# A change to a kernel

A Trainium2 kernel in raw Bass. Each change is traced through the code before it is run; then its result is given, and at the end why.

## The inputs

From the reference program:

~~~python
D_MODEL = 2048
BATCH = 1
SEQ = 256
DEPTH = 1
CHUNK = 64
Q_BLOCK = 128
N_MIXERS = 3
RMS_EPS = 1e-6
SB_HEADS = 16
SB_HEAD_DIM = D_MODEL // SB_HEADS
HG_HEADS = 16
HG_KEY_DIM = D_MODEL // HG_HEADS
HG_VAL_DIM = D_MODEL // HG_HEADS
HG_WIDTH = HG_HEADS * HG_KEY_DIM
MLA_HEADS = 16
MLA_NOPE = 128
MLA_ROPE = 64
MLA_V = 128
MLA_Q_RANK = 768
MLA_KV_RANK = 512
ROPE_THETA = 10000.0
D_FF = 4 * D_MODEL
N_META = 16
POOL_WIDTH = D_MODEL
POOL_WINDOWS = (2, 4, 8, 16)
N_POOL_GROUPS = len(POOL_WINDOWS)
POOL_GROUP = POOL_WIDTH // N_POOL_GROUPS
CONV_WIDTH = D_MODEL
CONV_K = 3
N_BRANCHES = 2
FFN_HIDDEN = ((8 * D_MODEL // 3 + 255) // 256) * 256
IN_PROJ_WIDTH = POOL_WIDTH + 3 * CONV_WIDTH + N_BRANCHES * D_MODEL
EPS = 1e-6
_drawn_inputs = setup_inputs
def setup_inputs(seed=0):
    out = dict(first_inputs(seed))
    for name, value in second_inputs(seed + 1).items():
        if name != "x":
            out[name + "_2"] = value
    return out
def setup_inputs(seed=0):
    import zlib
    import numpy as np
    out = dict(_drawn_inputs(seed))
    spreads = {}
    factors = {'norm_mix': 2.962,
     'norm_mix_g_2': 2.971,
     'b_gate_2': 8.0,
     'pool_scale_2': 31.704,
     'norm_ffn_g_2': 15.14,
     'norm_final_g_2': 7.751,
     'norm_mlp': 3.129}
    for name, (base, spread) in spreads.items():
        noise = np.random.default_rng([zlib.crc32(name.encode()), seed]).standard_normal(out[name].shape)
        drawn = base * np.exp(spread * noise) if base else spread * noise
        out[name] = __import__('jax').numpy.asarray(drawn.astype(out[name].dtype))
    for name, factor in factors.items():
        out[name] = (out[name] * factor).astype(out[name].dtype)
    return out
~~~

## The kernel

This version passes the check below. Parts that the changes do not touch are left out, as marked.

~~~python
from contextlib import ExitStack
import concourse.bass as bass
from concourse import mybir
ALU = mybir.AluOpType
ACT = mybir.ActivationFunctionType
F32 = mybir.dt.float32
F32R = mybir.dt.float32r
P = 128
D = 2048
NT = D // P
T = 256
MT = T // P
M = 16
TW = M + T
HD = 128
HEADS = D // HD
GH = 4
KT = 4
PW = 512
JT = PW // P
CH = D // (KT * P)
D_FF = 4 * D
FFN = 5632
WINDOWS = (2, 4, 8, 16)
EPS = 1e-6
QK_SCALE = HD ** -0.5
RAW = 4
UK = 2
UNITS = KT // UK
SPLIT = 4
AHEAD = SPLIT
PIECES = NT // UK
X_PARTS = ((0, 1), (1, 2), (2, 3), (3, 4), (4, 6), (6, 8))
KINDS = {
# ... lines 35 to 60 left out
TWO_PARTS = dict(act=1, mid=1)
FOUR = ("add", "relu2", "res2", "resb", "ga", "gb", "gbr", "co", "gate", "up")
PER_RUN = UNITS * UK * JT
RUNS = ((15, 15, 18, 16), (16, 15, 15, 18))
WIDE = dict([(f"u{g}", (M + 1 - w) // 2 * 2) for g, w in enumerate(WINDOWS)] + [("gc", M - 2), ("vv", M - 2)])
NORM_AT = (2, 3, 5)
NORM_CHUNK = 2
H_TURNS = ((0, 0), (0, 1), (0, 2), (1, 0))
NAMES = ("chunk", "full", "act", "low", "pool", "mid", "sq")
class Panel:
    def __init__(self, kind, weight, row0, col, chunks=CH, tile0=0, src=None, needs=None, pairs=0):
        self.kind, self.weight, self.row0, self.col = kind, weight, row0, col
        self.chunks, self.tile0, self.src, self.needs = chunks, tile0, src, needs
        self.pairs = pairs
    def counts(self):
        more = TWO_PARTS if self.pairs else {}
        return {k: KINDS[self.kind].get(k, 0) + more.get(k, 0) for k in NAMES}
ATTN = Panel("attn", None, 0, None)
class Stage:
    def __init__(self, name, iters, panels, index=None, norm=None, order=None, attn=None):
        self.name, self.iters, self.panels, self.norm = name, iters, panels, norm
        self.order = order or [(k, c) for k, p in enumerate(panels) for c in range(p.chunks)]
        self.attn = attn
        self.index = index or (lambda i, k: i * len(panels) + k)
def attn_steps(st, q):
    if st.attn is None:
        return []
    steps = [(g, st.attn + q - (8 * g + 4)) for g in range(HEADS // GH)]
    return [(g, s) for g, s in steps if 0 <= s <= 8]
def attn_over(st, q):
    return st.attn is None or st.attn + q - (8 * (HEADS // GH - 1) + 4) > 8
class Counts:
    def __init__(self):
        self.n = {k: 0 for k in NAMES}
        self.i, self.per = None, None
    def at(self, name, more=0):
        v = self.n[name] + more
        return v if self.i is None else self.i * self.per[name] + v
    def enter(self, stage, i):
        self.i = i
        self.start = dict(self.n)
        self.per = {k: 0 for k in NAMES}
        for p in stage.panels:
            self.per["chunk"] += p.chunks
            for k, v in p.counts().items():
                self.per[k] += v
    def leave(self, stage):
        self.i = None
        for k in NAMES:
            assert self.n[k] == self.start[k] + self.per[k], (stage.name, k)
            self.n[k] = self.start[k] + stage.iters * self.per[k]
    def event(self, kind):
        for k, v in KINDS[kind].items():
            self.n[k] += v
    def closed(self, panel):
        for k, v in panel.counts().items():
            self.n[k] += v
# ... lines 118 to 121 left out
    def add(name, iters, panels, makes=None, norm=None, index=None):
        assert norm is None or iters == 1
        stages.append(Stage(name, iters, panels, index, norm))
        made = []
        for i in range(iters):
            for p in panels:
                c.n["chunk"] += p.chunks
                c.closed(p)
                if makes and p.kind in makes:
                    made.append(c.n["low"])
        ready[name] = made
        return made
# ... lines 134 to 163 left out
    def loop2(name, kind, weight, col0, src, needs=None, pairs=0, **kw):
        add(name, 2, [Panel(kind, weight, 0, lambda i, h=h: col0 + i * 2 * PW + h * PW, src=src, needs=needs,
                            pairs=pairs) for h in range(2)], (kind,), **kw)
# ... lines 167 to 176 left out
    def gate_up(name, d, n, j0=0, norm=None, pairs=(0, 0)):
        return add(name, n, [Panel("gate", "w_gate_up", 0, lambda i: (d + i) * PW, src="B", needs="wo2", pairs=pairs[0]),
                             Panel("up", "w_gate_up", 0, lambda i: FFN + (d + i) * PW, src="B", needs="wo2",
                                   pairs=pairs[1])],
                   ("up",), norm=norm, index=lambda i, k: i + j0)
# ... lines 182 to 195 left out
def build(nc, x, meta, norm_mix, norm_mlp, final_norm, w_qkv, w_o1, w1, w2, norm_mix_2, w_in, b_gate,
# ... lines 197 to 201 left out
    with ExitStack() as ctx:
        top = [(nc.sbuf_base + 63) // 64 * 64]
        arena_bytes = 0
        def place(name, shape, dt=F32, at=None):
            size = 4
            for s in shape[1:]:
                size *= s
            size = (size + 31) // 32 * 32
            off = top[0] if at is None else at
            if at is None:
                top[0] += size
            return nc.alloc_sbuf_tensor_at(name, shape, dt, offset=off), off
        def sem(name):
            return ctx.enter_context(nc.semaphore(name))
        raw, _ = place("raw", [P, RAW, KT, PW])
        whi, _ = place("whi", [P, SPLIT, UK, PW], F32R)
        wlo, _ = place("wlo", [P, SPLIT, UK, PW], F32R)
        a_buf, a_off = place("a_buf", [P, 2, NT, TW], F32R)
        c_buf, _ = place("c_buf", [P, 2, NT, T], F32R, at=a_off + 64)
        d_buf, _ = place("d_buf", [P, 2, NT, T], F32R, at=a_off)
        top[0] += 64
        b_buf, b_off = place("b_buf", [P, 2, NT, T], F32R)
        a_hi, a_lo, b_hi, b_lo = a_buf[:, 0], a_buf[:, 1], b_buf[:, 0], b_buf[:, 1]
        c_hi, c_lo, d_hi, d_lo = c_buf[:, 0], c_buf[:, 1], d_buf[:, 0], d_buf[:, 1]
        h, _ = place("h", [P, NT, T])
        full, _ = place("full", [P, JT, T])
        U, u_off = place("U", [P, JT, TW])
        S1, s1_off = place("S1", [P, JT, TW])
        S2, s2_off = place("S2", [P, JT, TW])
        acc, _ = place("acc", [P, JT, T])
        rr, _ = place("rr", [P, TW])
        rr1, _ = place("rr1", [P, T])
        ms, _ = place("ms", [P, 2, TW])
        msum = rr[:, 0:M]
        meta_f = rr1[:].rearrange("p (t n) -> p t n", n=M)
        vec, _ = place("vec", [P, 176])
        ident, _ = place("ident", [P, P])
        ones, _ = place("ones", [P, P])
        negtri, _ = place("negtri", [P, P], F32R)
        negone, _ = place("negone", [P, P], F32R)
        stat, _ = place("stat", [P, 24])
        sq = stat[:, 8:16].rearrange("p (m g) -> p m g", m=MT)
        tok_ms, tok_root, tok_r = stat[:, 16:18], stat[:, 18:20], stat[:, 20:22]
        region = top[0]
        za, _ = place("za", [P, NT, T])
        G, _ = place("G", [P, NT, TW])
        at = region
        k_hi, _ = place("k_hi", [P, JT, T], F32R, at=at)
        k_lo, _ = place("k_lo", [P, JT, T], F32R, at=at + 4096)
        v_hi, _ = place("v_hi", [P, MT, PW], F32R, at=at + 8192)
        v_lo, _ = place("v_lo", [P, MT, PW], F32R, at=at + 12288)
        t1, _ = place("t1", [P, GH, 3 * P], at=at + 16384)
        pp, p_off = place("pp", [P, 2, GH, 3 * P], F32R, at=at + 22528)
        p_hi, p_lo = pp[:, 0], pp[:, 1]
        t2, _ = place("t2", [P, GH, 3 * P], at=u_off)
        top[0] = max(top[0], p_off + 2 * 4 * GH * 3 * P)
        acc2 = S1[:, :, 0:T]
        sqt = S2[:, :, 0:T]
        x_tok, _ = place("x_tok", [P, MT, D], at=region)
        meta_tok, _ = place("meta_tok", [M, D], at=region + 16384)
        x_sq, _ = place("x_sq", [P, MT, D], at=b_off)
        gm, _ = place("gm", [NT, P], at=region + 24576 + 1536)
        gv, _ = place("gv", [96, 2, P], at=region + 24576)
        tri32, _ = place("tri32", [P, P], at=region + 24576 + 1024)
        y_tok, _ = place("y_tok", [P, MT, D], at=region)
        g_rows, _ = place("g_rows", [P, D], at=region + 16384)
        y_sq = S2[:, :, 0:T].rearrange("p (m t) n -> p m t n", m=MT)
        y_last = full[:].rearrange("p (m t) n -> p m (t n)", m=MT)
        arena_bytes = top[0] - nc.sbuf_base
        ctx.enter_context(nc.sbuf_tensor("arena", [P, arena_bytes // 4], F32))
        ps = ctx.enter_context(nc.psum_tensor("ps", [P, 8, 512], F32))
        V_MIX, V_MLP, V_FIN1, V_MIX2, V_FFN2, V_PS = (NT * i for i in range(6))
        V_BG, V_CV, V_END = 6 * NT, 8 * NT, 11 * NT
        raw_landed = [sem(f"raw_landed{s}") for s in range(RAW)]
        w_hi = sem("w_hi")
        w_lo = sem("w_lo")
# ... lines 278 to 343 left out
        block = ctx.enter_context(nc.Block())
        def cast(ap):
            return ap.bitcast(F32)
        def gain(v0, j):
            return vec[:, bass.ds(v0 + j * JT, JT)].unsqueeze(2).to_broadcast([P, JT, T])
        def rows(r, n):
            return r.unsqueeze(1).to_broadcast([P, JT, n])
        def tiles(buf, j, lo=0, n=T):
            return buf[:, bass.ds(j * JT, JT), lo:lo + n]
        def narrow(half):
            return ps[:, 4 * half:4 * half + 2, :].rearrange("p b (t n) -> p (b t) n", t=2)
        def paired(half, part):
            return ps[:, 4 * half:4 * half + 4, part * T:(part + 1) * T]
        def wide(half, lo):
            return ps[:, 4 * half:4 * half + 4, lo:TW]
        def x_bank(i):
            return ps[:, (2, 3, 6, 7)[i % 4], :].rearrange("p (t n) -> p t n", t=UK)
        def x_part(i):
            return next(n for n, (a, b) in enumerate(X_PARTS) if a <= i < b)
        def x_full_at(i):
            return full[:, UK * (i % 2):UK * (i % 2) + UK, :]
        def run(eng, counts, body, behind=None):
            for st in stages:
                if st.iters == 1:
                    body(st, 0)
                else:
                    with eng.Fori(0, st.iters) as i:
                        counts.enter(st, i)
                        body(st, i)
                    counts.leave(st)
                if behind and behind[0] == st.name:
                    behind[1]()
        @block.sync
        def _(sp):
            cnt = Counts()
            def load_x(j):
                cols = slice(X_PARTS[j][0] * UK * P, X_PARTS[j][1] * UK * P)
                sp.dma_start(x_tok[:, :, cols], x[0, :, cols].rearrange("(m p) n -> p m n", p=P)
                             ).then_inc(x_landed[j], 16)
            def load_halves(n):
                rows0 = dram["w_qkv"][n * KT * P:(n + 1) * KT * P, 0:PW].rearrange("(t p) n -> p t n", p=P)
                sp.dma_start(raw[:, n, 0:UK, :], rows0[:, 0:UK, :]).then_inc(raw_first[n], 16)
                if n == 0:
                    load_x(1)
                    load_x(2)
                sp.dma_start(raw[:, n, UK:KT, :], rows0[:, UK:KT, :]).then_inc(raw_landed[n], 16)
            def load_vectors():
                for v, r0 in ((norm_mix[0], V_MIX), (norm_mlp[0], V_MLP), (final_norm, V_FIN1), (norm_mix_2, V_MIX2), (norm_ffn_2, V_FFN2),
                              (pool_scale, V_PS)):
                    sp.dma_start(gv[r0:r0 + NT, 0, :], v.rearrange("(t p) -> t p", p=P)).then_inc(vec_landed, 16)
                sp.dma_start(gv[0:2 * NT, 1, :], b_gate.rearrange("(t p) -> t p", p=P)).then_inc(vec_landed, 16)
                sp.dma_start(gv[2 * NT:5 * NT, 1, :], conv_w.rearrange("k (t p) -> (k t) p", p=P)
                             ).then_inc(vec_landed, 16)
                sp.dma_start(meta_tok[:], meta).then_inc(meta_landed, 16)
            load_x(0)
            def body(st, i):
                for k, c in st.order:
# ... lines 401 to 411 left out
                    if st.iters > 1 or n >= RAW:
                        sp.wait_ge(w_lo, cnt.at("chunk", 1 - RAW) * UNITS)
                    if st.name == "dn_2" and k == 0 and c == 0:
                        sp.dma_start(g_rows[:], norm_final_2.unsqueeze(0).to_broadcast([P, D])).then_inc(g_landed, 16)
                    r = p.row0 + c * KT * P
                    sp.dma_start(raw[:, n % RAW],
                                 src[r:r + KT * P, bass.ds(p.col(i), PW)].rearrange("(t p) n -> p t n", p=P)
                                 ).then_inc(raw_landed[n % RAW], 16)
                    cnt.n["chunk"] += 1
            def loops():
                for st in stages:
                    if st.iters == 1:
                        body(st, 0)
                    else:
                        with sp.Fori(0, st.iters) as i:
                            cnt.i = i
                            start = cnt.n["chunk"]
                            cnt.per = {"chunk": sum(p.chunks for p in st.panels)}
                            body(st, i)
                        cnt.i = None
                        cnt.n["chunk"] = start + st.iters * cnt.per["chunk"]
# ... lines 433 to 437 left out
            sp.wait_ge(stored, 16 * 3 * MT)
        def unit_of(n, u):
            return (n * UNITS + u) % SPLIT
        def landed_count(cnt, ahead):
            n = cnt.n["chunk"] + ahead
            base = 16 * (n // RAW + 1)
            if cnt.i is None:
                return base
            assert cnt.per["chunk"] % RAW == 0
            return cnt.i * (16 * cnt.per["chunk"] // RAW) + base
        @block.scalar
        def _(act):
            cnt = Counts()
            act.dma_start(gm[:], norm_mix[0].rearrange("(t p) -> t p", p=P)).then_inc(mix_landed, 16)
            def split_hi(ahead=AHEAD // UNITS):
                n = cnt.n["chunk"] + ahead
                if n >= n_chunks:
                    return
                act.wait_ge(raw_landed[n % RAW], landed_count(cnt, ahead))
                for u in range(UNITS):
                    if cnt.i is not None or n * UNITS + u >= SPLIT:
                        act.wait_ge(w_used, cnt.at("chunk", ahead) * UNITS + (u + 1 - SPLIT))
                    act.activation(whi[:, unit_of(n, u)], raw[:, n % RAW, u * UK:(u + 1) * UK, :],
                                   ACT.Copy).then_inc(w_hi, 1)
            def split_unit(n):
                if n % UNITS == 0 and n < UNITS * CH:
                    act.wait_ge(raw_first[n // UNITS], 16)
                else:
                    act.wait_ge(raw_landed[n // UNITS % RAW], 16 * (n // UNITS // RAW + 1))
                if n >= SPLIT:
                    act.wait_ge(w_used, n + 1 - SPLIT)
                act.activation(whi[:, n % SPLIT], raw[:, n // UNITS % RAW, n % UNITS * UK:(n % UNITS + 1) * UK, :],
                               ACT.Copy).then_inc(w_hi, 1)
            def piece_hi(i):
                act.wait_ge(x_full, i + 1)
                act.activation(a_hi[:, i * UK:(i + 1) * UK, M:TW], x_full_at(i), ACT.Copy).then_inc(x_hi, 1)
            def piece_out(i):
                act.activation(h[:, i * UK:(i + 1) * UK, :], x_bank(i), ACT.Copy).then_inc(x_out, 1)
            def first_panel():
                split_unit(0)
                act.wait_ge(x_full, 1)
                piece_out(0)
                split_unit(1)
                piece_hi(1)
                piece_out(1)
                split_unit(2)
                for i in range(2, PIECES):
                    piece_hi(i)
                    piece_out(i)
                    split_unit(i + 1)
                    if i in (5, 6):
                        token_squares(i - 5)
                split_unit(PIECES + 1)
                act.wait_ge(ms_ready, 1)
                act.activation(stat[:, 4:6], stat[:, 2:4], ACT.Sqrt).then_inc(root_ready, 1)
                for i in range(PIECES, PIECES + 2):
                    split_unit(i + 2)
            def token_squares(m):
                for part in x_landed:
                    act.wait_ge(part, 16)
                act.activation(x_sq[:, m, :], x_tok[:, m, :], ACT.Square,
                               accum_out=stat[:, m:m + 1]).then_inc(ssq_ready, 1)
            def cross_out(p, half):
                if p.pairs:
                    act.wait_ge(w_used, cnt.at("chunk") * UNITS)
                    act.wait_ge(full_ready, cnt.at("full"))
                    act.wait_ge(low_done, cnt.at("low"))
                    act.activation(full[:], paired(half, 1), ACT.Copy).then_inc(act_done, 1)
# ... lines 506 to 535 left out
            def root(k):
                act.wait_ge(ms_ready, NORM_AT[k])
                act.activation(ms[:, 1, M:TW], ms[:, 0, M:TW], ACT.Sqrt).then_inc(root_ready, 1)
                if k == 1:
                    act.wait_ge(ms_ready, NORM_AT[k] + 1)
                    act.activation(ms[:, 1, :], ms[:, 0, :], ACT.Sqrt).then_inc(root_ready, 1)
            def h_out(g):
                act.wait_ge(h_turned, g + 1)
                b = 2 + 4 * (g % 2)
                act.activation(y_tok[:, :, g * PW:(g + 1) * PW], ps[:, b:b + MT, :], ACT.Copy).then_inc(h_tok, 1)
            def weights_exp(g):
                act.wait_ge(arg_ready, g + 1)
                for b, hd in ((2, 0), (6, 2)):
                    last = act.activation(t1[:, hd:hd + 2, :], ps[:, b:b + 2, 0:3 * P], ACT.Exp)
                last.then_inc(a_exp, 1)
            def weights_hi(g):
                act.wait_ge(a_full, g + 1)
                act.activation(p_hi, t1[:], ACT.Copy).then_inc(aw_hi, 1)
            def softplus_ln(g):
                act.wait_ge(z_read, g + 1)
                act.activation(t1[:], t1[:], ACT.Exp).then_inc(act_chain, 1)
                act.wait_ge(act_chain, g + 1)
                act.activation(t1[:], t1[:], ACT.Ln, bias=1.0).then_inc(sp_ln, 1)
            def softplus_hi(g):
                act.wait_ge(sp_full, g + 1)
                act.activation(p_hi, t2[:], ACT.Copy).then_inc(sp_hi, 1)
            first_panel()
            split_early = [False]
            def body(st, i):
                for q, (k, c) in enumerate(st.order):
                    p = st.panels[k]
                    first = st.name == "q" and k == 0
                    if not first and not split_early[0]:
                        split_hi()
                    split_early[0] = False
                    cnt.n["chunk"] += 1
                    if st.norm is not None and k == 0 and c == NORM_CHUNK:
                        root(st.norm)
                    if st.name == "dn_2" and k == 3 and c == 0:
                        act.activation(ms[:, 1, 0:2], ms[:, 0, 0:2], ACT.Sqrt)
                    if st.name == "dn_0" and (k, c) in H_TURNS:
                        h_out(H_TURNS.index((k, c)))
                    for g, step in attn_steps(st, q):
                        if step == 7:
                            weights_hi(g)
                    if c == p.chunks - 1:
                        cross_out(p, k % 2)
                        if attn_over(st, q):
                            split_hi()
                            split_early[0] = True
                        evac(p, k // 2 if p.kind in ("k", "v") else st.index(i, k))
                        cnt.closed(p)
# ... lines 588 to 597 left out
            def meta_high():
                act.wait_ge(meta_step, 2)
                act.activation(a_hi[:, :, 0:M], meta_f, ACT.Copy).then_inc(meta_hi, 1)
            run(act, cnt, body, ("w1_3", meta_high))
            for m in range(MT):
# ... lines 603 to 617 left out
        def _(dve):
            cnt = Counts()
            mid = [0]
            def step(ins):
                mid[0] += 1
                ins.then_inc(dve_mid, 1)
                dve.wait_ge(dve_mid, cnt.at("mid", mid[0]))
            def split_lo(ahead=AHEAD // UNITS):
                n = cnt.n["chunk"] + ahead
                if n >= n_chunks:
                    return
                dve.wait_ge(raw_landed[n % RAW], landed_count(cnt, ahead))
                for u in range(UNITS):
                    dve.wait_ge(w_hi, cnt.at("chunk", ahead) * UNITS + (u + 1))
                    s = unit_of(n, u)
                    dve.tensor_tensor(wlo[:, s], raw[:, n % RAW, u * UK:(u + 1) * UK, :], cast(whi[:, s]),
                                      ALU.subtract).then_inc(w_lo, 1)
            dve.memset(ones[:], 1.0).then_inc(consts, 1)
            dve.memset(acc[:], 0.0).then_inc(acc_zero, 1)
            dve.wait_ge(vec_t, 1)
            dve.tensor_copy(vec[:, 0:NT], ps[:, 5, 0:NT]).then_inc(vec_ready, 1)
            dve.wait_ge(vec_ready, 1)
            def piece(i):
                dve.wait_ge(tr_done, i + 1)
                g = vec[:, V_MIX + i * UK:V_MIX + (i + 1) * UK].unsqueeze(2).to_broadcast([P, UK, T])
                if i == 0:
                    dve.tensor_tensor(a_hi[:, 0:UK, M:TW], x_bank(0), g, ALU.mult).then_inc(x_hi, 1)
                dve.tensor_tensor(x_full_at(i), x_bank(i), g, ALU.mult).then_inc(x_full, 1)
                dve.wait_ge(x_full, i + 1)
            def piece_lo(i):
                dve.wait_ge(x_hi, i + 1)
                dve.tensor_tensor(a_lo[:, i * UK:(i + 1) * UK, M:TW], x_full_at(i),
                                  cast(a_hi[:, i * UK:(i + 1) * UK, M:TW]), ALU.subtract).then_inc(x_lo, 1)
            def split_unit(n):
                dve.wait_ge(w_hi, n + 1)
                dve.tensor_tensor(wlo[:, n % SPLIT], raw[:, n // UNITS % RAW, n % UNITS * UK:(n % UNITS + 1) * UK, :],
                                  cast(whi[:, n % SPLIT]), ALU.subtract).then_inc(w_lo, 1)
            def first_panel():
                piece(0)
                piece_lo(0)
                for i in range(1, PIECES):
                    piece(i)
                    split_unit(i - 1)
                    piece_lo(i)
                split_unit(PIECES - 1)
                split_unit(PIECES)
                token_rms()
                for i in range(PIECES, PIECES + 3):
                    split_unit(i + 1)
                token_rows()
            def vectors():
                dve.wait_ge(vec_t, 2)
                dve.tensor_copy(vec[:, 0:V_END], ps[:, 7, T:T + V_END]).then_inc(vec_ready, 1)
                dve.wait_ge(vec_ready, 2)
            def token_rms():
                dve.wait_ge(ssq_ready, 2)
                dve.tensor_scalar(stat[:, 2:4], stat[:, 0:2], 1.0 / D, EPS, ALU.mult, ALU.add).then_inc(ms_ready, 1)
                dve.wait_ge(root_ready, 1)
                dve.reciprocal(stat[:, 6:8], stat[:, 4:6]).then_inc(rstd_ready, 1)
                dve.wait_ge(rstd_ready, 1)
                for m in range(MT):
                    last = dve.tensor_scalar(S2[:, m, 0:P], ident[:], stat[:, 6 + m:7 + m], None, ALU.mult)
                last.then_inc(diag_ready, 1)
            def token_rows():
                dve.wait_ge(rr_mm, 1)
                dve.tensor_copy(rr[:, M:TW], ps[:, 7, 0:T]).then_inc(diag_ready, 1)
                dve.wait_ge(diag_ready, 2)
            def meta_operand():
                meta_raw = U[:, 0, 0:NT * M]
                dve.wait_ge(meta_t, 1)
                dve.tensor_copy(meta_raw, ps[:, 6, T:T + NT * M]).then_inc(meta_step, 1)
                dve.wait_ge(meta_step, 1)
                dve.tensor_tensor(meta_f, meta_raw.rearrange("p (t n) -> p t n", n=M),
                                  vec[:, V_MIX2:V_MIX2 + NT].unsqueeze(2).to_broadcast([P, NT, M]),
                                  ALU.mult).then_inc(meta_step, 1)
                dve.wait_ge(meta_step, 2)
                dve.tensor_tensor(U[:, 1, 0:NT * M], meta_raw, meta_raw, ALU.mult).then_inc(meta_step, 1)
                dve.wait_ge(meta_step, 3)
                dve.tensor_reduce(msum, U[:, 1, 0:NT * M].rearrange("p (t n) -> p n t", n=M), mybir.AxisListType.X,
                                  ALU.add).then_inc(meta_step, 1)
            def meta_low():
                dve.wait_ge(meta_hi, 1)
                dve.tensor_tensor(a_lo[:, :, 0:M], meta_f, cast(a_hi[:, :, 0:M]), ALU.subtract).then_inc(meta_step, 1)
            def z_out(g):
                dve.wait_ge(z_ready, g + 1)
# ... lines 703 to 722 left out
            def softplus_sum(g):
                dve.wait_ge(sp_ln, g + 1)
                dve.tensor_tensor(t2[:], t2[:], t1[:], ALU.add).then_inc(sp_raw, 1)
            def softplus_lo(g):
                dve.wait_ge(sp_hi, g + 1)
                dve.tensor_tensor(p_lo, t2[:], cast(p_hi), ALU.subtract).then_inc(sp_lo, 1)
            def weights_lo(g):
                dve.wait_ge(aw_hi, g + 1)
                dve.tensor_tensor(p_lo, t1[:], cast(p_hi), ALU.subtract).then_inc(aw_lo, 1)
            def attn_out(g):
                mid[0] = 0
# ... lines 734 to 746 left out
            def norm(k):
                dve.wait_ge(norm_mm, k + 1)
                dve.tensor_scalar(ms[:, 0, M:TW], ps[:, 7, 0:T], 1.0 / D, EPS, ALU.mult, ALU.add).then_inc(ms_ready, 1)
                dve.wait_ge(root_ready, NORM_AT[k])
                if k != 1:
                    dve.reciprocal(rr[:, M:TW], ms[:, 1, M:TW]).then_inc(rstd_ready, 1)
                else:
                    dve.reciprocal(rr1[:], ms[:, 1, M:TW]).then_inc(norm_mid, 1)
                    dve.wait_ge(norm_mid, 1)
                    dve.tensor_tensor(ms[:, 0, M:TW], ps[:, 6, M:TW], rr1[:], ALU.mult).then_inc(norm_mid, 1)
                    dve.wait_ge(norm_mid, 2)
                    dve.tensor_tensor(ms[:, 0, M:TW], ms[:, 0, M:TW], rr1[:], ALU.mult)
                    dve.tensor_copy(ms[:, 0, 0:M], ps[:, 6, 0:M]).then_inc(norm_mid, 1)
                    dve.wait_ge(norm_mid, 3)
                    dve.tensor_scalar(ms[:, 0, :], ms[:, 0, :], 1.0 / D, EPS, ALU.mult, ALU.add).then_inc(ms_ready, 1)
                    dve.wait_ge(root_ready, NORM_AT[k] + 1)
                    dve.reciprocal(rr[:], ms[:, 1, :]).then_inc(norm_mid, 1)
                    dve.wait_ge(norm_mid, 4)
                    dve.tensor_tensor(rr[:, M:TW], rr[:, M:TW], rr1[:], ALU.mult).then_inc(rstd_ready, 1)
# ... lines 766 to 836 left out
            def row_sum(half, j, turned):
                cols = bass.ds(j * PW, PW)
                dve.wait_ge(w_used, cnt.at("chunk") * UNITS)
                dve.wait_ge(full_ready, cnt.at("full"))
                dve.wait_ge(h_tok, turned)
                dve.tensor_tensor(y_tok[:, :, cols], y_tok[:, :, cols], ps[:, 4 * half:4 * half + MT, :],
                                  ALU.add).then_inc(full_ready, 1)
            def first_sums():
                dve.wait_ge(act_done, cnt.at("act"))
                dve.tensor_reduce(tok_ms, sq[:, :, 0:3], mybir.AxisListType.X, ALU.add).then_inc(y_ms, 1)
                dve.wait_ge(y_ms, 1)
                dve.tensor_scalar(tok_ms, tok_ms, 1.0 / D, EPS, ALU.mult, ALU.add).then_inc(y_ms, 1)
# ... lines 849 to 867 left out
            def low_part(p, j):
# ... lines 869 to 884 left out
                dve.wait_ge(act_done, cnt.at("act", 1 + int(bool(p.pairs))))
                dve.tensor_tensor(lo, src, cast(hi), ALU.subtract).then_inc(low_done, 1)
            def add_squares(dst, squares, made):
                dve.wait_ge(act_done, cnt.at("act", made))
                dve.tensor_tensor(dst, dst, squares, ALU.add).then_inc(sq_step, 1)
            def after(p, j):
                kind, made = p.kind, p.counts()["act"]
                if KINDS[kind].get("low"):
                    low_part(p, j)
                if kind in ("res", "resb"):
                    dve.wait_ge(tri_ready, 5 if kind == "res" else 7)
                    add_squares(acc[:], sqt, made)
                if kind == "res2":
                    dve.wait_ge(tri_ready, 6)
                    add_squares(acc2, sqt, made - 1)
                    add_squares(acc[:], U[:, :, 0:T], made)
            folded = [0]
            def fold_sums(k):
                sums = (acc, acc2) if k == 1 else (acc,)
                dve.wait_ge(sq_step, cnt.n["sq"])
                for s in sums:
                    last = dve.tensor_tensor(s[:, 0:2, :], s[:, 0:2, :], s[:, 2:4, :], ALU.add)
                folded[0] += 1
                last.then_inc(sums_step, 1)
                dve.wait_ge(sums_step, folded[0])
                for s in sums:
                    last = dve.tensor_tensor(s[:, 0, :], s[:, 0, :], s[:, 1, :], ALU.add)
                last.then_inc(sums_ready, 1)
# ... lines 913 to 977 left out
            def conv(j):
                y, t = S1[:, :, 0:T], S2[:, :, 0:T]
                pool.wait_ge(full_ready, cnt.at("full", 1))
                for tap in range(3):
                    dst = y if tap == 0 else t
                    pool.tensor_tensor(dst, U[:, :, M - 2 + tap:TW - 2 + tap], gain(V_CV + tap * NT, j),
                                       ALU.mult).then_inc(pool_done, 1)
                    pool.wait_ge(pool_done, cnt.at("pool", 2 * tap if tap else 1))
                    if tap > 0:
                        pool.tensor_tensor(tiles(G, j) if tap == 2 else y, y, t, ALU.add).then_inc(pool_done, 1)
                        pool.wait_ge(pool_done, cnt.at("pool", 2 * tap + 1))
            def mask(t, before, after, g):
                pool.wait_ge(before, g + 1)
                for hd in range(GH):
                    v = t[:, hd, :].rearrange("p (b n) -> p b n", n=P)[:, 0:3:2, :]
                    last = pool.affine_select(out=v, in_=v, compare_op=ALU.is_gt, fill=0.0, base=0,
                                              pattern=[[0, 2], [1, P]], channel_multiplier=-1)
                last.then_inc(after, 1)
# ... lines 996 to 1028 left out
            def fresh_sums(norms):
                pool.wait_ge(norm_mm, norms)
                if norms == 1:
                    pool.memset(acc2, 0.0)
                pool.memset(acc[:], 0.0).then_inc(tri_ready, 1)
                pool.wait_ge(tri_ready, 5 + norms)
# ... lines 1035 to 1046 left out
        def _(pe):
            cnt = Counts()
            pe.wait_ge(consts, 2)
            def warm(n):
                for _ in range(n):
                    pe.matmul(ps[:, 4, 0:P], ones[:], ones[:], start=True, stop=True, skip_group_check=True)
            def piece(i):
                pe.wait_ge(x_landed[x_part(i)], 16)
                if i >= 4:
                    pe.wait_ge(x_full, i - 3)
                    pe.wait_ge(x_out, i - 3)
                for t in range(UK):
                    for m in range(MT):
                        last = pe.transpose(x_bank(i)[:, t, m * P:(m + 1) * P],
                                            x_tok[:, m, (i * UK + t) * P:(i * UK + t + 1) * P], ident[:])
                last.then_inc(tr_done, 1)
            warm(5)
            pe.wait_ge(mix_landed, 16)
            pe.transpose(ps[:, 5, 0:NT], gm[:], ident[0:NT, 0:NT]).then_inc(vec_t, 1)
            warm(1)
            piece(0)
            warm(4)
            piece(1)
            def vectors():
                pe.wait_ge(vec_landed, 16 * 8)
                pe.wait_ge(diag_ready, 2)
                for b, v0, v1 in ((0, 0, V_BG), (1, V_BG, V_END)):
                    last = pe.transpose(ps[:, 7, T + v0:T + v1], gv[0:v1 - v0, b, :], ident[0:v1 - v0, 0:v1 - v0])
                last.then_inc(vec_t, 1)
            def meta_turn():
                pe.wait_ge(meta_landed, 16)
                pe.wait_ge(x_out, PIECES)
                for t in range(NT):
                    last = pe.transpose(ps[:, 6, T + t * M:T + (t + 1) * M], meta_tok[:, t * P:(t + 1) * P],
                                        ident[0:M, 0:M])
                last.then_inc(meta_t, 1)
            def token_rows():
                pe.wait_ge(diag_ready, 1)
                for m in range(MT):
                    last = pe.matmul(ps[:, 7, m * P:(m + 1) * P], ones[:], S2[:, m, 0:P], start=(m == 0),
                                     stop=(m == MT - 1), skip_group_check=True)
                last.then_inc(rr_mm, 1)
            bufs = {"A": (a_buf, M), "B": (b_buf, 0), "C": (c_buf, 0), "D": (d_buf, 0)}
            def three(out, w_h, w_l, x_h, x_l, start, stop):
                pe.matmul(out, w_h, x_h, start=start, stop=False, skip_group_check=True)
                pe.matmul(out, w_h, x_l, start=False, stop=False, skip_group_check=True)
                return pe.matmul(out, w_l, x_h, start=False, stop=stop, skip_group_check=True)
            def paired_chunk(p, c, k):
# ... lines 1095 to 1112 left out
                for u in range(UNITS):
                    pe.wait_ge(w_lo, cnt.at("chunk") * UNITS + (u + 1))
                    for kt in range(UK):
                        for j in range(JT):
# ... lines 1117 to 1123 left out
            def chunk(p, c, half):
# ... lines 1125 to 1129 left out
                for u in range(UNITS):
                    s = unit_of(n, u)
                    kts = [(kt, p.tile0 + c * KT + u * UK + kt) for kt in range(UK)]
                    first = c == 0 and u == 0
                    stop = c == p.chunks - 1 and u == UNITS - 1
                    if p.kind == "q" and n < CH:
                        pe.wait_ge(x_hi, c * UNITS + u + 1)
                    pe.wait_ge(w_hi, cnt.at("chunk") * UNITS + (u + 1))
                    if p.kind in ("v", "sum", "fin", "last"):
                        toks = [slice(off + m * P, off + (m + 1) * P) for m in range(MT)]
                        for part in (hi, lo):
                            for kt, x in kts:
                                for m in range(MT):
                                    pe.matmul(ps[:, 4 * half + m, :], part[:, x, toks[m]], whi[:, s, kt, :],
                                              start=first and kt == 0 and part is hi, stop=False,
                                              skip_group_check=True)
                        pe.wait_ge(w_lo, cnt.at("chunk") * UNITS + (u + 1))
                        for kt, x in kts:
                            for m in range(MT):
                                last = pe.matmul(ps[:, 4 * half + m, :], hi[:, x, toks[m]], wlo[:, s, kt, :],
                                                 start=False, stop=stop and kt == UK - 1, skip_group_check=True)
                    else:
                        wide_ = p.kind in WIDE
                        lo_col = WIDE[p.kind] if wide_ else 0
                        tok = slice(lo_col, TW) if wide_ else slice(off, off + T)
                        alone = wide_ or p.kind in FOUR
                        if wide_:
                            outs = [ps[:, 4 * half + j, lo_col:TW] for j in range(JT)]
                        elif alone:
                            outs = [ps[:, 4 * half + j, 0:T] for j in range(JT)]
                        else:
                            outs = [ps[:, 4 * half + j // 2, (j % 2) * T:(j % 2 + 1) * T] for j in range(JT)]
                        products = [(kt, x, j) for kt, x in kts for j in range(JT)]
                        joint = products[:p.pairs] if first else []
                        for kt, x, j in joint:
# ... lines 1165 to 1174 left out
                        if p.kind == "q" and n < CH and c * UNITS + u + 2 < PIECES:
                            piece(c * UNITS + u + 2)
                        pe.wait_ge(w_lo, cnt.at("chunk") * UNITS + (u + 1))
                        for kt, x in kts:
                            for j in range(JT):
# ... lines 1180 to 1184 left out
            def scores(g):
                pe.wait_ge(low_done, cnt.at("low", -1 if g > 0 else 0))
                if g > 0:
                    pe.wait_ge(full_ready, cnt.at("full"))
                def product(hd, out, w, x, start=False):
                    return pe.matmul(ps[:, hb[hd], out], w, x, start=start, stop=False, skip_group_check=True)
                heads = [(hd, g * GH + hd) for hd in range(GH)]
# ... lines 1192 to 1203 left out
            def suffix_sums(g):
                pe.wait_ge(sp_lo, g + 1)
                pe.wait_ge(tri_ready, 5)
                for part in (p_hi, p_lo):
                    for hd in range(GH):
                        pe.matmul(ps[:, hb[hd], 0:3 * P], negtri[:], part[:, hd, :], start=False, stop=False,
                                  skip_group_check=True)
                    for hd in range(GH):
                        last = pe.matmul(ps[:, hb[hd], P:T], negone[:], part[:, hd, T:T + P], start=False,
                                         stop=part is p_lo, skip_group_check=True)
                last.then_inc(arg_ready, 1)
            def values(g):
                pe.wait_ge(aw_lo, g + 1)
                def product(hd, out, w, x, start=False, stop=False):
                    return pe.matmul(ps[:, hb[hd], out], w[:, hd * HD:(hd + 1) * HD], x, start=start, stop=stop,
                                     skip_group_check=True)
# ... lines 1220 to 1232 left out
            def norm(k):
                pe.wait_ge(sums_ready, k + 1)
                last = pe.matmul(ps[:, 7, 0:T], ones[:], acc[:, 0, :], start=True, stop=True, skip_group_check=True)
                if k == 1:
                    pe.wait_ge(meta_step, 5)
                    pe.matmul(ps[:, 6, 0:M], ones[:], msum, start=True, stop=True, skip_group_check=True)
                    last = pe.matmul(ps[:, 6, M:TW], ones[:], acc2[:, 0, :], start=False, stop=True,
                                     skip_group_check=True)
                last.then_inc(norm_mm, 1)
            gated = [0]
            def turn_h(g):
                pe.wait_ge(full_ready, gated[0] - (g == 0))
                if g >= 2:
                    pe.wait_ge(h_tok, g - 1)
                for m in range(MT):
                    for t in range(JT):
                        last = pe.transpose(ps[:, 2 + 4 * (g % 2) + m, t * P:(t + 1) * P],
                                            h[:, g * JT + t, m * P:(m + 1) * P], ident[:])
                last.then_inc(h_turned, 1)
            def last_chunks(p, half):
                n = cnt.n["chunk"]
                units = [(unit_of(n, u), n * UNITS + u + 1, p.tile0 + KT + u * UK) for u in range(2 * UNITS)]
                for c in (1, 2):
                    pe.wait_ge(low_done, ready[p.needs][c])
                for m in range(MT):
                    tok = slice(m * P, (m + 1) * P)
                    for s, count, x in units:
                        if m == 0:
                            pe.wait_ge(w_hi, count)
                        for part in (d_hi, d_lo):
                            for kt in range(UK):
                                pe.matmul(ps[:, 4 * half + m, :], part[:, x + kt, tok], whi[:, s, kt, :], start=False,
                                          stop=False, skip_group_check=True)
                        if m == 0:
                            pe.wait_ge(w_lo, count)
                        for kt in range(UK):
                            last = pe.matmul(ps[:, 4 * half + m, :], d_hi[:, x + kt, tok], wlo[:, s, kt, :],
                                             start=False, stop=s == units[-1][0] and kt == UK - 1,
                                             skip_group_check=True)
                    last.then_inc(y_part, 1)
                cnt.n["chunk"] += 2
            def banks_free(st, k):
                back = -1
                if st.name == "q" and k < 2:
                    return
                if st.name == "kv" and k >= 2 and k % 2 == 0 or st.name == "w_o" and k == 0:
                    back = -2
                if st.name == "w_o" and k == 1:
                    back = 0
                if st.name == "pw" and k == 1:
                    pe.wait_ge(dve_mid, cnt.at("mid", 1 - KINDS["ga"]["mid"] - TWO_PARTS["mid"]))
                    return
                pe.wait_ge(full_ready, cnt.at("full", back))
# ... lines 1286 to 1328 left out
_INS = ["x", "meta_tokens_2", "norm_mix", "norm_mlp", "final_norm", "sb_w_qkv", "sb_w_o", "mlp_w1", "mlp_w2",
        "norm_mix_g_2", "w_in_2", "b_gate_2", "pool_w_2", "pool_scale_2", "conv_w_2", "conv_out_w_2", "w_o_2",
        "norm_ffn_g_2", "w_gate_up_2", "w_down_2", "norm_final_g_2"]
def kernel(**inputs):
# ... lines 1333 to 1337 left out
    for name in _INS:
        a = np.ascontiguousarray(inputs[name])
        arrays[f"in_{name}_dram"] = a
        args.append(nc.dram_tensor(f"in_{name}_dram", a.shape, mybir.dt.from_np(a.dtype), kind="ExternalInput").ap())
    out = nc.dram_tensor("out_dram", (1, T, D), F32, kind="ExternalOutput").ap()
# ... lines 1343 to 1346 left out
~~~

## The check

Each version is built for the chip and then run in the instruction-level simulator with its race detector on. The run must end, and the outputs must be finite and agree with the reference within bounds. A version can fail by a data race, a semaphore race, a deadlock, NaN or inf, wrong values, a read of memory that it has not written, or a refusal by the build. The simulator fills memory that was never written with NaN and refuses most reads of bytes that still belong to an earlier tile.

## Change 1, to the kernel above

~~~diff
--- before.py
+++ after.py
@@ -214,15 +214,17 @@
         def sem(name):
             return ctx.enter_context(nc.semaphore(name))
         raw, _ = place("raw", [P, RAW, KT, PW])
-        whi, _ = place("whi", [P, SPLIT, UK, PW], F32R)
-        wlo, _ = place("wlo", [P, SPLIT, UK, PW], F32R)
+        whi, _ = place("whi", [P, SPLIT, UK, PW + M], F32R)
+        wlo, _ = place("wlo", [P, SPLIT, UK, PW + M], F32R)
         a_buf, a_off = place("a_buf", [P, 2, NT, TW], F32R)
-        c_buf, _ = place("c_buf", [P, 2, NT, T], F32R, at=a_off + 64)
-        d_buf, _ = place("d_buf", [P, 2, NT, T], F32R, at=a_off)
+        c_buf, _ = place("c_buf", [P, 2, NT, TW], F32R, at=a_off + 64)
+        d_buf, _ = place("d_buf", [P, 2, NT, TW], F32R, at=a_off)
         top[0] += 64
-        b_buf, b_off = place("b_buf", [P, 2, NT, T], F32R)
-        a_hi, a_lo, b_hi, b_lo = a_buf[:, 0], a_buf[:, 1], b_buf[:, 0], b_buf[:, 1]
-        c_hi, c_lo, d_hi, d_lo = c_buf[:, 0], c_buf[:, 1], d_buf[:, 0], d_buf[:, 1]
+        b_buf, b_off = place("b_buf", [P, 2, NT, TW], F32R)
+        a_hi, a_lo = a_buf[:, 0], a_buf[:, 1]
+        b_hi, b_lo = b_buf[:, 0, :, 0:T], b_buf[:, 1, :, 0:T]
+        c_hi, c_lo = c_buf[:, 0, :, 0:T], c_buf[:, 1, :, 0:T]
+        d_hi, d_lo = d_buf[:, 0, :, 0:T], d_buf[:, 1, :, 0:T]
         h, _ = place("h", [P, NT, T])
         full, _ = place("full", [P, JT, T])
         U, u_off = place("U", [P, JT, TW])
@@ -231,7 +233,6 @@
         acc, _ = place("acc", [P, JT, T])
         rr, _ = place("rr", [P, TW])
         rr1, _ = place("rr1", [P, T])
-        ms, _ = place("ms", [P, 2, TW])
         msum = rr[:, 0:M]
         meta_f = rr1[:].rearrange("p (t n) -> p t n", n=M)
         vec, _ = place("vec", [P, 176])
@@ -243,6 +244,7 @@
         sq = stat[:, 8:16].rearrange("p (m g) -> p m g", m=MT)
         tok_ms, tok_root, tok_r = stat[:, 16:18], stat[:, 18:20], stat[:, 20:22]
         region = top[0]
+        ms, _ = place("ms", [P, 2, TW], at=region + 26624)
         za, _ = place("za", [P, NT, T])
         G, _ = place("G", [P, NT, TW])
         at = region
@@ -250,8 +252,8 @@
         k_lo, _ = place("k_lo", [P, JT, T], F32R, at=at + 4096)
         v_hi, _ = place("v_hi", [P, MT, PW], F32R, at=at + 8192)
         v_lo, _ = place("v_lo", [P, MT, PW], F32R, at=at + 12288)
-        t1, _ = place("t1", [P, GH, 3 * P], at=at + 16384)
-        pp, p_off = place("pp", [P, 2, GH, 3 * P], F32R, at=at + 22528)
+        t1, _ = place("t1", [P, GH, 3 * P], at=u_off + 4 * GH * 3 * P)
+        pp, p_off = place("pp", [P, 2, GH, 3 * P], F32R, at=at + 16384)
         p_hi, p_lo = pp[:, 0], pp[:, 1]
         t2, _ = place("t2", [P, GH, 3 * P], at=u_off)
         top[0] = max(top[0], p_off + 2 * 4 * GH * 3 * P)
@@ -457,7 +459,7 @@
                 for u in range(UNITS):
                     if cnt.i is not None or n * UNITS + u >= SPLIT:
                         act.wait_ge(w_used, cnt.at("chunk", ahead) * UNITS + (u + 1 - SPLIT))
-                    act.activation(whi[:, unit_of(n, u)], raw[:, n % RAW, u * UK:(u + 1) * UK, :],
+                    act.activation(whi[:, unit_of(n, u), :, 0:PW], raw[:, n % RAW, u * UK:(u + 1) * UK, :],
                                    ACT.Copy).then_inc(w_hi, 1)
             def split_unit(n):
                 if n % UNITS == 0 and n < UNITS * CH:
@@ -466,7 +468,7 @@
                     act.wait_ge(raw_landed[n // UNITS % RAW], 16 * (n // UNITS // RAW + 1))
                 if n >= SPLIT:
                     act.wait_ge(w_used, n + 1 - SPLIT)
-                act.activation(whi[:, n % SPLIT], raw[:, n // UNITS % RAW, n % UNITS * UK:(n % UNITS + 1) * UK, :],
+                act.activation(whi[:, n % SPLIT, :, 0:PW], raw[:, n // UNITS % RAW, n % UNITS * UK:(n % UNITS + 1) * UK, :],
                                ACT.Copy).then_inc(w_hi, 1)
             def piece_hi(i):
                 act.wait_ge(x_full, i + 1)
@@ -630,7 +632,7 @@
                 for u in range(UNITS):
                     dve.wait_ge(w_hi, cnt.at("chunk", ahead) * UNITS + (u + 1))
                     s = unit_of(n, u)
-                    dve.tensor_tensor(wlo[:, s], raw[:, n % RAW, u * UK:(u + 1) * UK, :], cast(whi[:, s]),
+                    dve.tensor_tensor(wlo[:, s, :, 0:PW], raw[:, n % RAW, u * UK:(u + 1) * UK, :], cast(whi[:, s, :, 0:PW]),
                                       ALU.subtract).then_inc(w_lo, 1)
             dve.memset(ones[:], 1.0).then_inc(consts, 1)
             dve.memset(acc[:], 0.0).then_inc(acc_zero, 1)
@@ -650,8 +652,9 @@
                                   cast(a_hi[:, i * UK:(i + 1) * UK, M:TW]), ALU.subtract).then_inc(x_lo, 1)
             def split_unit(n):
                 dve.wait_ge(w_hi, n + 1)
-                dve.tensor_tensor(wlo[:, n % SPLIT], raw[:, n // UNITS % RAW, n % UNITS * UK:(n % UNITS + 1) * UK, :],
-                                  cast(whi[:, n % SPLIT]), ALU.subtract).then_inc(w_lo, 1)
+                dve.tensor_tensor(wlo[:, n % SPLIT, :, 0:PW],
+                                  raw[:, n // UNITS % RAW, n % UNITS * UK:(n % UNITS + 1) * UK, :],
+                                  cast(whi[:, n % SPLIT, :, 0:PW]), ALU.subtract).then_inc(w_lo, 1)
             def first_panel():
                 piece(0)
                 piece_lo(0)
@@ -1140,13 +1143,13 @@
                         for part in (hi, lo):
                             for kt, x in kts:
                                 for m in range(MT):
-                                    pe.matmul(ps[:, 4 * half + m, :], part[:, x, toks[m]], whi[:, s, kt, :],
+                                    pe.matmul(ps[:, 4 * half + m, :], part[:, x, toks[m]], whi[:, s, kt, 0:PW],
                                               start=first and kt == 0 and part is hi, stop=False,
                                               skip_group_check=True)
                         pe.wait_ge(w_lo, cnt.at("chunk") * UNITS + (u + 1))
                         for kt, x in kts:
                             for m in range(MT):
-                                last = pe.matmul(ps[:, 4 * half + m, :], hi[:, x, toks[m]], wlo[:, s, kt, :],
+                                last = pe.matmul(ps[:, 4 * half + m, :], hi[:, x, toks[m]], wlo[:, s, kt, 0:PW],
                                                  start=False, stop=stop and kt == UK - 1, skip_group_check=True)
                     else:
                         wide_ = p.kind in WIDE
@@ -1261,12 +1264,12 @@
                             pe.wait_ge(w_hi, count)
                         for part in (d_hi, d_lo):
                             for kt in range(UK):
-                                pe.matmul(ps[:, 4 * half + m, :], part[:, x + kt, tok], whi[:, s, kt, :], start=False,
+                                pe.matmul(ps[:, 4 * half + m, :], part[:, x + kt, tok], whi[:, s, kt, 0:PW], start=False,
                                           stop=False, skip_group_check=True)
                         if m == 0:
                             pe.wait_ge(w_lo, count)
                         for kt in range(UK):
-                            last = pe.matmul(ps[:, 4 * half + m, :], d_hi[:, x + kt, tok], wlo[:, s, kt, :],
+                            last = pe.matmul(ps[:, 4 * half + m, :], d_hi[:, x + kt, tok], wlo[:, s, kt, 0:PW],
                                              start=False, stop=s == units[-1][0] and kt == UK - 1,
                                              skip_group_check=True)
                     last.then_inc(y_part, 1)
~~~

### Trace

1. The hunks in order.
- `whi`, `wlo`: row width `PW` to `PW + M` (512 to 528).
- `c_buf`, `d_buf`, `b_buf`: tile stride 256 to 272 elements. The `b/c/d` views are cut to `0:T`.
- `ms`: leaves its private place and goes to `region + 26624`.
- `t1`: from `region + 16384` to `u_off + 6144`. `pp`: from `region + 22528` to `region + 16384`.
- ACT and DVE split code, and PE `chunk`/`last_chunks`: slices `0:PW` on the `whi`/`wlo` rows.
- No semaphore or PSUM bank changes.

2. Space, per partition.
- `whi` and `wlo` are each 4·2·528·4 = 16896 against 16384, so +1024 together.
- `b_buf` is 2·16·272·4 = 34816 against 32768, so +2048.
- `ms` leaves the private part: −2176. `region` therefore moves up 896.
- The region's end was `pp`: 22528 + 12288 = 34816. Now `pp` ends at 28672, while `za` + `G` = 16384 + 17408 = 33792 sets the top, 1024 less.
- Net: 896 − 1024 = −128 bytes. The arena shrinks, so the build has space.

3. Width 528. The split writes `whi[:, unit_of(n, u), :, 0:PW]` from `raw[:, n % RAW, u*UK:(u+1)*UK, :]`; both are [128, 2, 512]. DVE writes `wlo` with the same slice and casts the same slice of `whi`. In the token-major matmuls the moving operand is `whi[:, s, kt, 0:PW]`, 512 columns, one bank. `last_chunks` is cut for both `whi` and `wlo`. Feature-major weight slices are in left-out lines of `chunk` and `paired_chunk`; those lines are unchanged. The 16 pad columns are touched by no printed operand. First unit n=0 goes to slot 0, n=3 to slot 3, and n=4 to slot 0 after `w_used >= 1`; slots are unchanged.

4. Does the new stride make A, C and D collide differently?
- A tile t is 1088t to 1088t+1088. C tile t is 64+1088t to 1088t+1088, exactly A's columns 16..271. D tile t is A's columns 0..255.
- The lo half begins 17408 further on for all three. C ends at `a_off + 34880`, inside the reserve of `top[0] += 64`.
- Formerly a C tile could cross two A tiles. A now meets C and D only at the same tile number.
- `meta_high` writes `a_hi[:, :, 0:M]` after stage `w1_3`. C no longer contains those columns at all. D does, as it did before.
- `bufs` hands the whole B, C and D buffers with offset 0 to PE, and their token slices stop at 256. Unwritten pad columns are not read in printed lines.
- `x_sq` needs 16384 bytes at `b_off` and fits.

5. `t1` occupies 6144..12288 from `u_off`. `U` is 0..4352, `S1` 4352..8704, `S2` 8704..13056, and `t2` 0..6144. `t1` and `t2` do not overlap, but `t1` covers most of `S1` and `S2`. Who else uses those during attention?
- `token_rms` writes `S2[:, m, 0:P]` and PE `token_rows` reads it. DVE waits `rr_mm >= 1` before going on, so the diagonal is dead.
- `sqt` (S2) serves `res` evacuations. A `w_o` panel contracts over all heads, so its closing evacuation needs `attn_out(3)`, by which time `weights_lo(3)` has read `t1`.
- `acc2` (S1) is cleared by the pool in `fresh_sums(1)` after `norm_mm >= 1`, later still.
- `attn_out` is partly left out. Whether it takes a temporary in S1 or S2 cannot be seen, and this remains an open risk.

6. `pp` at 16384..28672 lies over `meta_tok` (16384..24576), `gv`, `tri32` and `gm` (24576..26624). Is any of these live when `softplus_hi(0)` writes? `meta_turn` reads `meta_tok` into bank 6, and the old `t1` and `pp` together covered the same startup buffers. The write by ACT comes after `sp_full`, later than the `t1` write by DVE that used to fall on `meta_tok`. The exact `z_out` and `meta_operand` positions are left out, but no earlier overwrite arises.

7. `ms` at 26624..28800 avoids `gm`, which ends at 26624. `y_tok` (0..16384) and `g_rows` (16384..24576) also miss it. It overlaps `pp`'s last 2048 bytes and `G` (16384..33792).
- `norm(0)` writes `ms` after the sums over `w_o` output, which depend on all `values` matmuls. `pp` is dead.
- `norm(1)` writes row 0, ACT roots it, and DVE takes `rr[:]` from row 1. Conv output into `G` needs an evacuation scaled by that `rr`, so these reads come first.
- `norm(2)` writes only `ms[:, 0, M:TW]`, and `root(2)` writes `ms[:, 1, M:TW]`. Both come after the second mixer's sums, when the contents of `G` have been consumed. The three real norms are sound.

8. One more reader: `if st.name == "dn_2" and k == 3 and c == 0: act.activation(ms[:, 1, 0:2], ms[:, 0, 0:2], ACT.Sqrt)`. Nothing printed reads its result; it appears to bring in the Sqrt table. Which value does it read?
- Formerly, the meta-token mean squares plus EPS from `norm(1)`, all positive, since `norm(2)` leaves columns 0..15 alone.
- Now row 0 columns 0 and 1 are bytes 26624..26632. Relative to `G` that is 10240 = 9·1088 + 448: tile 9, columns 112 and 113.
- `conv(j)` for j=2 writes `tiles(G, j)`, tiles 8..11, columns 0..255, with `y + t`. Those bytes are overwritten after `norm(1)`.

9. Sign of those values: a conv output is a signed sum of products with signed `conv_w`. Over 128 partitions and two columns there are 256 values, and many would be negative. A square root of a negative is NaN, written to `ms[:, 1, 0:2]`. If a left-out evacuation later replaces tile 9 of `G` by sigmoid gates, the values would be positive and no NaN would arise. The printed code shows only the conv as last writer. The final norm uses `stat`, so the NaN would not travel to the output, but it does arise on the way. The Trainium skill does not say what Sqrt gives for a negative input.

10. Is step 8 also a race? The pool's `G` write precedes the `wo2`, gate and up stages through DVE's `pool_done` wait and the later `full_ready` waits, so ACT at `dn_2` is ordered behind it. No race follows there.

11. Weighing. Space, strides, slices and the three real norms close. The strongest finding is the Sqrt in `dn_2`, which now reads signed `G` data in place of positive mean squares. This should bring NaN on the way, unless a hidden line leaves gates in `G`. A hidden S1/S2 temporary in `attn_out` is the second risk and would show as a race or wrong values. The forecast is NaN at the `dn_2` Sqrt.

Verdict before the run: it produces NaN or inf (chance of passing: 37 in 100).

### Result

The version read memory that it had not written, or went out of bounds.

~~~text
RuntimeError: Attempt to read data for sbuf tensor ms_70 (id: 27) accessed memory that's potentially conflicting with
  - G_72 (line 213, 
~~~

## Why change 1 failed

Another version passed the same check. Against the failing version:

~~~diff
--- before.py
+++ after.py
@@ -574,7 +574,7 @@
                     if st.norm is not None and k == 0 and c == NORM_CHUNK:
                         root(st.norm)
                     if st.name == "dn_2" and k == 3 and c == 0:
-                        act.activation(ms[:, 1, 0:2], ms[:, 0, 0:2], ACT.Sqrt)
+                        act.activation(stat[:, 22:24], stat[:, 2:4], ACT.Sqrt)
                     if st.name == "dn_0" and (k, c) in H_TURNS:
                         h_out(H_TURNS.index((k, c)))
                     for g, step in attn_steps(st, q):
~~~

The message says a read of `ms` touched memory that potentially conflicts with `G`. The cut message names no instruction, but the passing version differs only in the `dn_2` `act.activation`, so that read is the one.

Change 1 puts `ms` at `region + 26624`. `za` fills 16384 bytes, so `G` runs from 16384 to 33792 past `region`. `ms[:, 0, 0:2]` is 10240 bytes into `G`, which is 9·1088 + 448: tile 9, columns 112 and 113. `norm(1)` writes all of `ms[:, 0, :]`. Later the pool's `conv(2)` writes `tiles(G, j)`, tiles 8 to 11, over it. `norm(2)` rewrites only `ms[:, 0, M:TW]`, so columns 0 and 1 remain `G` bytes when `dn_2` reads them as `ms`. The rule comes from the check: for most reads, bytes read under a name must have been last written under it.

The repair reads `stat[:, 2:4]`, positive mean squares from `token_rms`, and writes `stat[:, 22:24]`, which no printed name covers. That cures the fault. In the passing kernel the private `ms` protected the line.

On a chip only the checker objects, by the code: no printed line reads the result, and `norm(2)` already overwrites neighbouring `G` bytes in the version that passed. The chip is not run.

The trace in hindsight. The forecast was wrong in its symptom, though its cause was right: it named NaN, and the checker refused the read first. Step 8 decided it, with the right bytes, tile 9, columns 112 and 113, and the missing rewrite by `norm(2)`.

Step 9 is false in "it does arise on the way" and step 11 in "The forecast is NaN at the `dn_2` Sqrt": the run ended on the ownership of the bytes, whatever their sign. Step 9 also rested on a guess about what `G` held.

Steps 5, 6 and 7 leaned on left-out lines: parts of `attn_out` and `z_out`, the place where `meta_operand` is called, and the evacuations. The passing version keeps those layouts, so their doubts close for the simulator. The second risk, a temporary in S1 or S2, did not show there.

To carry over. When a buffer is moved over another, list every read of it, dummy reads included, and check that each column read was written under that name after the other buffer's last write; a partial rewrite such as `M:TW` leaves the rest foreign.
